# A change to a kernel

A Trainium2 kernel in raw Bass. Each change is traced through the code before it is run; then its result is given, and at the end why.

## The inputs

From the reference program:

~~~python
D_MODEL = 2048
BATCH = 1
SEQ = 256
DEPTH = 1
SSM_EXPAND = 2
D_INNER = SSM_EXPAND * D_MODEL
SSM_HEAD_DIM = 64
SSM_HEADS = D_INNER // SSM_HEAD_DIM
SSM_GROUPS = 8
SSM_STATE = 128
SSM_CONV = 4
SSM_CHUNK = 128
SSM_GN = SSM_GROUPS * SSM_STATE
SSM_CONV_DIM = D_INNER + 2 * SSM_GN
ATTN_HEADS = 32
ATTN_KV_HEADS = 4
ATTN_HEAD_DIM = 64
ATTN_GROUP = ATTN_HEADS // ATTN_KV_HEADS
ATTN_WIDTH = ATTN_HEADS * ATTN_HEAD_DIM
KV_WIDTH = ATTN_KV_HEADS * ATTN_HEAD_DIM
WINDOW = 128
N_BRANCH = 2
D_FF = 5632
FFN_CONV = 3
NORM_EPS = 1e-5
IN_SPLITS = (D_INNER, D_INNER + SSM_CONV_DIM, D_INNER + SSM_CONV_DIM + SSM_HEADS,
             D_INNER + SSM_CONV_DIM + SSM_HEADS + ATTN_WIDTH,
             D_INNER + SSM_CONV_DIM + SSM_HEADS + ATTN_WIDTH + KV_WIDTH,
             D_INNER + SSM_CONV_DIM + SSM_HEADS + ATTN_WIDTH + 2 * KV_WIDTH)
IN_PROJ_DIM = D_INNER + SSM_CONV_DIM + SSM_HEADS + ATTN_WIDTH + 2 * KV_WIDTH + N_BRANCH * D_MODEL
def setup_inputs(seed: int = 0) -> dict:
    key = jax.random.key(seed)
    ks = jax.random.split(key, 20)
    f32 = jnp.float32
    L = DEPTH
    def nrm(k, shape, scale):
        return jax.random.normal(k, shape, f32) * scale
    dt0 = jnp.exp(jax.random.uniform(ks[5], (L, SSM_HEADS), f32, np.log(1e-3), np.log(1e-1)))
    dt_bias = dt0 + jnp.log(-jnp.expm1(-dt0))
    return {
        'x': nrm(ks[0], (BATCH, SEQ, D_MODEL), 1.0),
        'attn_norm_w': 1.0 + nrm(ks[1], (L, D_MODEL), 0.02),
        'w_in': nrm(ks[2], (L, D_MODEL, IN_PROJ_DIM), D_MODEL ** -0.5),
        'ssm_conv_w': nrm(ks[3], (L, SSM_CONV, SSM_CONV_DIM), SSM_CONV ** -0.5),
        'ssm_conv_b': nrm(ks[4], (L, SSM_CONV_DIM), 0.02),
        'dt_bias': dt_bias,
        'a_log': jnp.log(jax.random.uniform(ks[6], (L, SSM_HEADS), f32, 1.0, 16.0)),
        'd_skip': 1.0 + nrm(ks[7], (L, SSM_HEADS), 0.02),
        'ssm_norm_w': 1.0 + nrm(ks[8], (L, D_INNER), 0.02),
        'attn_sinks': nrm(ks[9], (L, ATTN_HEADS), 0.5),
        'w_ssm_out': nrm(ks[10], (L, D_INNER, D_MODEL), D_INNER ** -0.5),
        'w_attn_out': nrm(ks[11], (L, ATTN_WIDTH, D_MODEL), ATTN_WIDTH ** -0.5),
        'w_o': nrm(ks[12], (L, D_MODEL, D_MODEL), D_MODEL ** -0.5),
        'ffn_norm_w': 1.0 + nrm(ks[13], (L, D_MODEL), 0.02),
        'w_ffn_in': nrm(ks[14], (L, D_MODEL, 2 * D_FF), D_MODEL ** -0.5),
        'ffn_conv_w': nrm(ks[15], (L, FFN_CONV, D_FF), FFN_CONV ** -0.5),
        'ffn_conv_b': nrm(ks[16], (L, D_FF), 0.02),
        'w_ffn_out': nrm(ks[17], (L, D_FF, D_MODEL), D_FF ** -0.5),
        'final_norm_w': 1.0 + nrm(ks[18], (D_MODEL,), 0.02),
    }
def setup_inputs(seed=0):
    import zlib
    import numpy as np
    out = dict(_drawn_inputs(seed))
    spreads = {}
    factors = {'attn_norm_w': 3.119,
     'ssm_conv_b': 3.874,
     'd_skip': 64.0,
     'ssm_norm_w': 5.382,
     'attn_sinks': 12.249,
     'ffn_norm_w': 3.886,
     'ffn_conv_b': 5.672,
     'final_norm_w': 8.07}
    for name, (base, spread) in spreads.items():
        noise = np.random.default_rng([zlib.crc32(name.encode()), seed]).standard_normal(out[name].shape)
        drawn = base * np.exp(spread * noise) if base else spread * noise
        out[name] = __import__('jax').numpy.asarray(drawn.astype(out[name].dtype))
    for name, factor in factors.items():
        out[name] = (out[name] * factor).astype(out[name].dtype)
    return out
~~~

## The kernel

This version passes the check below. Parts that the changes do not touch are left out, as marked.

~~~python
from contextlib import ExitStack
import concourse.bass as bass
from concourse import mybir
F32 = mybir.dt.float32
F32R = mybir.dt.float32r
ALU = mybir.AluOpType
ACT = mybir.ActivationFunctionType
AX = mybir.AxisListType
ds = bass.ds
P = 128
SEQ = 256
TT = SEQ // P
# ... lines 13 to 15 left out
SH, HD = 64, 64
G, NS = 8, 128
HG = SH // G
GW = DI // G
AH, KVH = 32, 4
# ... lines 21 to 69 left out
def build(nc, x, params, w_in, w_ssm, w_attn, w_o, w_fi, w_fo, fnorm, out):
# ... lines 71 to 74 left out
    with ExitStack() as ctx:
# ... lines 76 to 89 left out
        ident, top = place("ident", [P, P], top)
# ... lines 91 to 99 left out
        KB, NA, NSM = 1024, 48, DI // P
# ... lines 101 to 109 left out
        lg, a = place("lg", [P, 4, 2, 3 * P], region + 80 * KB)
        kcur, a = place("kcur", [P, SEQ], a)
        vcur, a = place("vcur", [P, TT, HD], a)
# ... lines 113 to 119 left out
        pT, a = place("pT", [P, 2, 2 * 3 * P], a)
# ... lines 121 to 141 left out
        triu = masks[:, 0, :]
        strict, a = place("strict", [P, P], a)
# ... lines 144 to 162 left out
        ps = ctx.enter_context(nc.psum_tensor("ps", [P, 8, 512], F32))
        A, B, M = 0, 2, 4
        def quarter_turned(i):
            if i == 3:
                return ps[:, M:M + 4, 0:SEQ]
            if i == 2:
                return acts[:, KD + 8:KD + 12, :]
            return ps[:, M + 2 * i:M + 2 * i + 2, :].rearrange("p b (c n) -> p (b c) n", c=2)
        def sem(name):
            return ctx.enter_context(nc.semaphore(name))
        raw_landed = [sem(f"raw_landed{i}") for i in range(SLOTS)]
        hi_ready, lo_ready, unit_used = sem("hi_ready"), sem("lo_ready"), sem("unit_used")
        pair_free = {A: sem("pair_a_free"), B: sem("pair_b_free")}
        x_landed = [sem(f"x_landed{j}") for j in range(4)]
        h1_landed = [sem(f"h1_landed{t}") for t in range(TT)]
        norm_landed, par_landed, fw_landed = sem("norm_landed"), sem("par_landed"), sem("fw_landed")
        ident_ready, consts_ready, squares_done = sem("ident_ready"), sem("consts_ready"), sem("squares_done")
        mean_ready, rstd_ready = sem("mean_ready"), sem("rstd_ready")
        panel_added, rb_ready, rt_turned = sem("panel_added"), sem("rb_ready"), sem("rt_turned")
        panel_turned = sem("panel_turned")
        norm_turned, uh_ready, u_ready = sem("norm_turned"), sem("uh_ready"), sem("u_ready")
        dt_abs, dt_exp, dt_done, dt_turned, dtt_ready = (sem("dt_abs"), sem("dt_exp"), sem("dt_done"),
                                                         sem("dt_turned"), sem("dtt_ready"))
        cum_done, acol_ready, cum_stored = sem("cum_done"), sem("acol_ready"), sem("cum_stored")
        k_turned, kdup_ready, k_cur, v_cur = sem("k_turned"), sem("kdup_ready"), sem("k_cur"), sem("v_cur")
        q_scaled = sem("q_scaled")
# ... lines 189 to 195 stand in the diff
        y_done, y_skipped, y_gated, y_squared = sem("y_done"), sem("y_skipped"), sem("y_gated"), sem("y_squared")
        y_summed, y_meaned, y_mean_ready, y_rstd = sem("y_summed"), sem("y_meaned"), sem("y_mean_ready"), sem("y_rstd")
        y_spread, y_rt, y_kept = sem("y_spread"), sem("y_rt"), sem("y_kept")
        ah_ready, al_ready = sem("ah_ready"), sem("al_ready")
        half_kept, cs_ready = sem("second_half_kept"), sem("cs_ready")
        sgs_ready, sga_ready = sem("sgs_ready"), sem("sga_ready")
        merged, m_turned, mh_ready, ml_ready = sem("merged"), sem("m_turned"), sem("mh_ready"), sem("ml_ready")
        gs_ready, fconv_first, fconv_done, gelu_ready = (
            sem("gs_ready"), sem("fconv_first"), sem("fconv_done"), sem("gelu_ready"))
        ht_ready, hh_ready, hl_ready = sem("ht_ready"), sem("hh_ready"), sem("hl_ready")
        tile0_done = sem("tile0_done")
        y_final, out_written = (sem("y_final_vector"), sem("y_final_scalar")), sem("out_written")
# ... lines 208 to 211 left out
        def _(sp):
# ... lines 213 to 252 left out
            def row_load(g):
                sp.dma_start(rows_b[:].rearrange("p h c n -> p (h c n)"),
                             cum_rows[g:g + 1, :].to_broadcast([P, HG * SEQ])).then_inc(rows_landed, 16)
# ... lines 256 to 286 left out
            sp.dma_start(fw[:], fnorm.to_broadcast([P, D])).then_inc(fw_landed, 16)
# ... lines 288 to 300 left out
        def _(po):
            po.memset(ident[:], 0.0)
            po.drain()
            po.affine_select(out=ident[:], in_=ident[:], compare_op=ALU.not_equal, fill=1.0,
                             base=0, pattern=[[-1, P]], channel_multiplier=1).then_inc(ident_ready, 1)
            po.memset(neghalf[:], -0.5)
            po.memset(inv_w[:], 1.0 / GW)
            po.memset(masks[:], 1.0)
            po.memset(strict[:], 1.0)
            for h in range(AH):
                po.memset(nslope[:, h:h + 1], -2.0 ** (-8.0 / AH * (h + 1)))
            po.iota(disti[:, 0:P], [[-1, P]], base=0, channel_multiplier=1)
            po.iota(disti[:, P:3 * P], [[-1, 2 * P]], base=P, channel_multiplier=1)
            po.drain()
            for i in (0, 2):
                po.affine_select(out=masks[:, i, :], in_=masks[:, i, :], compare_op=ALU.is_ge, fill=0.0,
                                 base=0, pattern=[[1, P]], channel_multiplier=-1)
            po.affine_select(out=strict[:], in_=strict[:], compare_op=ALU.is_ge, fill=0.0,
                             base=-1, pattern=[[-1, P]], channel_multiplier=1)
            po.tensor_copy(dist[:], disti[:])
            po.drain()
            po.affine_select(out=dist[:, 0:P], in_=dist[:, 0:P], compare_op=ALU.is_ge, fill=BIG,
                             base=0, pattern=[[-1, P]], channel_multiplier=1)
            po.affine_select(out=dist[:, P:3 * P], in_=dist[:, P:3 * P], compare_op=ALU.is_ge, fill=BIG,
                             base=P, pattern=[[-1, 2 * P]], channel_multiplier=1)
            po.drain()
            po.affine_select(out=dist[:, P:3 * P], in_=dist[:, P:3 * P], compare_op=ALU.is_ge, fill=BIG,
                             base=-1, pattern=[[1, 2 * P]], channel_multiplier=-1).then_inc(consts_ready, 1)
            def root(n, t0=0, t1=TT):
                po.wait_ge(mean_ready, n)
                po.tensor_tensor(rstd[:, t0:t1], ssum[:, t0:t1], neghalf[:, t0:t1], ALU.pow).then_inc(rstd_ready, 1)
            root(1)
            def y_root(k):
                po.wait_ge(y_mean_ready, k + 1)
                po.tensor_tensor(rstd[:], ssum[:], neghalf[:], ALU.pow).then_inc(y_rstd, 1)
            with po.Fori(0, G) as g:
                y_root(g)
            def k_static(h):
                po.tensor_copy(kcur[:], kdup[:, ds(h, 1), :].rearrange("p a n -> p (a n)")).then_inc(k_cur, 1)
            def v_static(h):
                po.tensor_copy(vcur[:], vtok[:, :, ds(h * HD, HD)]).then_inc(v_cur, 1)
            def q_scaled_in(j, pair, n):
# ... lines 343 to 360 stand in the diff
        @block.scalar
        def _(act):
            def hi_of(s, d):
                act.wait_ge(raw_landed[s % SLOTS], d * 4 + 16 * (s // SLOTS + 1))
                if s >= SLOTS:
                    act.wait_ge(unit_used, d + (s - SLOTS + 1))
                act.activation(hi[:, s % SLOTS, :], raw[:, s % SLOTS, :], ACT.Copy).then_inc(hi_ready, 1)
            def half_keep(pair, done):
                act.wait_ge(unit_used, done)
                act.activation(hb[:], ps[:, pair:pair + 2, SEQ:2 * SEQ], ACT.Copy).then_inc(half_kept, 1)
            def x_squares(t, j):
                for i in range(2):
                    act.wait_ge(x_landed[2 * j + i], 16 * TT)
                act.drain()
                return act.activation(xsq[:], x_tok[:, t, j * (D // 2):(j + 1) * (D // 2)], ACT.Square,
                                      accum_out=ss[:, t, j:j + 1])
            def tile_hi(name, base, k):
                act.wait_ge(norm_turned, base + k % (4 if base else KD) + 1)
                act.activation(uHL[:, k, 0, :], ps[:, M + k % 4, 0:SEQ], ACT.Identity,
# ... lines 380 to 399 left out
            act.activation(dt_hl[:, :, 0, :], raw[:, U_DT % SLOTS, :].rearrange("p (k n) -> p k n", n=SH),
                           ACT.Copy).then_inc(hi_ready, 1)
            def dt_keep():
                act.wait_ge(unit_used, U_DT + 1)
                act.activation(hb[0:SH, 0], ps[0:SH, M + 1, SEQ:2 * SEQ], ACT.Copy)
                act.activation(hb[0:SH, 1], ps[SH:P, M + 1, 0:SEQ], ACT.Copy).then_inc(half_kept, 1)
            def dt_exps():
                act.wait_ge(dt_abs, 1)
                act.wait_ge(par_landed, 16)
                act.activation(dtw[:, 1, :], dtw[:, 1, :], ACT.Exp, scale=-1.0)
                act.activation(dtw[:, 7, 0:1], par[0:SH, PC["a_log"]:PC["a_log"] + 1], ACT.Exp).then_inc(dt_exp, 1)
            def att_exps(h, i):
# ... lines 412 to 426 stand in the diff
                               ps[:, M + 3, SEQ:2 * SEQ], ACT.Copy).then_inc(attn_out, 1)
            def att_side(h, u, older=True, newer=True):
                if u == 1 and older:
                    att_keep(h - 1, 1)
                    att_turned(h - 1, 2)
                    att_exps(h - 1, 3)
                if u == 3:
                    if older:
                        att_keep(h - 1, 2)
                        att_turned(h - 1, 3)
                    if newer:
                        att_exps(h, 0)
                if u == 5:
                    if older:
                        att_keep(h - 1, 3)
                    if newer:
                        att_turned(h, 0)
                        att_exps(h, 1)
                if u == 7 and newer:
                    att_keep(h, 0)
                    att_turned(h, 1)
                    att_exps(h, 2)
            def conv_start(n, tiles):
                act.wait_ge(cs_ready, n)
                for i, (slot, ch) in enumerate(tiles):
                    act.activation(cv[:, slot, :], cs[:, i, :], ACT.Identity,
                                   scale=pcol("conv_w", ch * TAPS + (TAPS - 1)), bias=pcol("conv_b", ch)) \
                        .then_inc(conv_first, 1)
            def silu_conv(k):
                act.wait_ge(conv_done, k * 3 + 3)
                act.activation(sv[:].rearrange("p a n -> p (a n)"), cv[:].rearrange("p a n -> p (a n)"),
                               ACT.Silu).then_inc(sv_ready, 1)
# ... lines 459 to 461 left out
            def drops(k, c):
                if c == 0:
                    act.wait_ge(rows_landed, k * 16 + 16)
                for h in range(HG):
                    act.activation(dec[:, h, 2 * c, :], rows_b[:, h, c, :], ACT.Relu, scale=-1.0,
                                   bias=acol[:, c, ds(k * HG + h, 1)])
            def decays(k):
                act.drain()
                for c in (0, 2):
                    act.activation(dec[:, :, c, :], dec[:, :, c, :], ACT.Exp, scale=-1.0)
            def cross_decays(k):
                for h in range(HG):
                    last = act.activation(dec[:, h, 1, :], rows_b[:, h, 1, :], ACT.Exp,
                                          bias=acol[:, 2, ds(k * HG + h, 1)])
# ... lines 476 to 517 left out
            def keys_side(u):
# ... lines 519 to 532 left out
                if u == 5:
                    act.wait_ge(k_turned, 1)
                    act.activation(kdup[:].rearrange("p (a h) n -> p a (h n)", a=2), ps[:, M + 2:M + 4, :],
                                   ACT.Copy, scale=HD ** -0.5).then_inc(kdup_ready, 1)
                if u == 15:
                    act.wait_ge(cum_done, 1)
                    act.activation(acol[:].rearrange("p a n -> p (a n)"), ps[:, M + 1, 0:3 * SH], ACT.Copy)
                    act.activation(act_rows[:], ps[0:SH, M + 1, SEQ:2 * SEQ], ACT.Copy).then_inc(acol_ready, 1)
# ... lines 541 to 566 left out
            def q_block(h, body, older=True):
                for u in range(Q_UN):
                    hi_of(U_Q + u, h * Q_UN)
                    if u == 2 and older:
                        q_second(h)
                    if u == 6:
                        act.wait_ge(pair_free[A if older else B], h + J_Q)
                        half_keep(B, h * Q_UN + (U_Q + 4))
                    body(u)
            def first_head(u):
                if u == 3:
                    gate(sgs, A, U_X + X_UN, sgs_ready)
                if u == 7:
                    act.wait_ge(y_kept, G)
                att_side(0, u, older=False)
            q_block(0, first_head, older=False)
            def later_head(h, u):
                att_side(h, u)
                if u % 2 == 0:
                    c = ds(h * 16 + (2 * u - 16), 4)
                    act.activation(aHs[:, c, :], acts[:, c, :], ACT.Copy).then_inc(ah_ready, 1)
            with act.Fori(1, KVH - 1) as h:
# ... lines 589 to 594 left out
                    gate(sgs, A, d + U_M, sgs_ready)
            def attn_hi(i):
                act.activation(aHa[:, 4 * i:4 * i + 4, :], acts[:, NSM + 4 * i:NSM + 4 * i + 4, :],
                               ACT.Copy).then_inc(ah_ready, 1)
            for u in range(M_UN):
                hi_of(U_M + u, 0)
                if u == 2:
# ... lines 602 to 618 stand in the diff
                    hi_of(U_M + u, m * M_UN)
                    next_gate(m * M_UN, u)
                    merge_gates(m * M_UN, u)
            def merged_hi(i):
                act.wait_ge(m_turned, i + 1)
                act.activation(mH[:, 4 * i:4 * i + 4, :], quarter_turned(i), ACT.Copy).then_inc(mh_ready, 1)
            last = (M_IT - 1) * M_UN
            for u in range(M_UN - 8):
# ... lines 627 to 629 left out
                if u in (19, 21, 27):
                    merged_hi((19, 21, 27).index(u))
# ... lines 632 to 634 left out
            def square_panel(n, j):
                act.wait_ge(panel_added, n)
                for t in range(TT):
                    act.drain()
                    last = act.activation(sqo[:], h1[:, t, j * W5:(j + 1) * W5], ACT.Square, accum_out=ss[:, t, j:j + 1])
# ... lines 640 to 653 left out
            def gate_start(f):
                act.wait_ge(gs_ready, f + 1)
                for i in range(2):
                    act.activation(gv[:, i, :], gs[:, i, :], ACT.Identity,
                                   scale=pcol("ffn_conv_w", f * (2 * FTAPS) + (i * FTAPS + FTAPS - 1)),
                                   bias=pcol("ffn_conv_b", f * 2 + i)).then_inc(fconv_first, 1)
# ... lines 660 to 662 left out
            def h_hi(f):
                act.wait_ge(ht_ready, f + 1)
                act.activation(hH[:, ds(f * 2, 2), :], ht[:], ACT.Copy).then_inc(hh_ready, 1)
# ... lines 666 to 706 left out
            for t in range(TT):
                act.wait_ge(panel_added, 8 + t)
                act.drain()
                act.activation(sqo[:], h1[:, t, 3 * W5:D], ACT.Square, accum_out=ss[:, t, 3:4]).then_inc(squares_done, 1)
# ... lines 711 to 714 left out
        def _(ve):
# ... lines 716 to 719 left out
            def mean(n, t0=0, t1=TT):
                ve.tensor_reduce(ssum[:, t0:t1, None], ss[:, t0:t1, 0:n], op=ALU.add, axis=AX.X)
                ve.drain()
                ve.tensor_scalar(ssum[:, t0:t1], ssum[:, t0:t1], 1.0 / D, EPS, ALU.mult, ALU.add).then_inc(mean_ready, 1)
# ... lines 724 to 739 left out
            def spread(n):
                ve.wait_ge(rstd_ready, n)
                ve.tensor_copy(rb[:], rstd[:, :, None].to_broadcast([P, TT, P])).then_inc(rb_ready, 1)
            def take_rt(n):
                ve.wait_ge(rt_turned, n)
                ve.tensor_copy(rt[:], ps[:, M, 0:SEQ])
                ve.drain()
# ... lines 747 to 749 left out
            def scaled(dst, pair, n):
                halves(dst, pair, n)
                ve.drain()
# ... lines 753 to 757 left out
            ve.drain()
# ... lines 759 to 763 left out
            def dt_take():
# ... lines 765 to 767 left out
                ve.drain()
                ve.tensor_tensor(W(0), W(0), hb[0:SH, 1], ALU.add)
                ve.drain()
                ve.tensor_tensor(W(0), W(0), rt[0:SH, :], ALU.mult)
                ve.drain()
                ve.tensor_scalar(W(0), W(0), par[0:SH, PC["dt_bias"]:PC["dt_bias"] + 1], None, ALU.add)
                ve.drain()
# ... lines 775 to 777 left out
            def atanh_start():
                ve.wait_ge(dt_exp, 1)
                ve.tensor_scalar(W(3), W(1), 2.0, None, ALU.add)
                ve.drain()
                ve.reciprocal(W(4), W(3))
                ve.drain()
                ve.tensor_tensor(W(3), W(1), W(4), ALU.mult)
                ve.drain()
                ve.tensor_tensor(W(4), W(3), W(3), ALU.mult)
                ve.drain()
                ve.tensor_scalar(W(5), W(4), 1.0 / 17, None, ALU.mult)
                ve.drain()
            def atanh_terms(*ns):
                for n in ns:
                    ve.scalar_tensor_tensor(out=W(5), in0=W(5), scalar=1.0 / n, in1=W(4), op0=ALU.add, op1=ALU.mult)
                    ve.drain()
            def dt_end():
                ve.scalar_tensor_tensor(out=W(5), in0=W(5), scalar=1.0, in1=W(3), op0=ALU.add, op1=ALU.mult)
                ve.drain()
                ve.scalar_tensor_tensor(out=W(0), in0=W(5), scalar=2.0, in1=W(2), op0=ALU.mult, op1=ALU.add)
                ve.drain()
                ve.tensor_scalar(W(6), W(0), dtw[:, 7, 0:1], -1.0, ALU.mult, ALU.mult).then_inc(dt_done, 1)
            ve.wait_ge(consts_ready, 1)
            def dt_side(u):
# ... lines 802 to 812 left out
                if u == 13:
                    ve.wait_ge(dt_turned, 1)
                    ve.tensor_copy(dtt[:].rearrange("p a c n -> p (a c n)"), ps[:, M, 0:2 * TT * SH]).then_inc(dtt_ready, 1)
                if u == 17:
                    skips = par[:, PC["d_skip"]:PC["d_skip"] + SH].rearrange("p (i j) -> p i j", j=2)
                    for j in range(2):
                        r = slice(j * HD, (j + 1) * HD)
# ... lines 820 to 825 stand in the diff
                for j in range(2):
                    last = ve.scalar_tensor_tensor(out=lg[:, i, j, :], in0=dist[:],
                                                   scalar=nslope[:, ds(h * HK + (2 * i + j), 1)],
# ... lines 829 to 837 stand in the diff
                ve.drain()
                ve.tensor_scalar(S[:, 1, :], S[:, 4, :], -1.0, None, ALU.mult)
                ve.tensor_tensor(pairs(S[:, 2, :]), sink, pairs(S[:, 4, :]), ALU.subtract).then_inc(max_ready, 1)
            def att_probs(h, i):
                S = stat[:, i]
                ve.wait_ge(exps_done, h * 4 + (i + 1))
                ve.tensor_tensor(S[:, 4, :], S[:, 3, :], S[:, 2, :], ALU.add)
# ... lines 845 to 853 stand in the diff
                    att_probs(h - 1, 2 + u // 2)
                if u in (4, 6):
                    att_probs(h, u // 2 - 2)
            def att_side(h, u, older=True):
                if u == 0 and older:
                    att_logits(h - 1, 3)
                if u in (2, 4, 6):
# ... lines 861 to 863 left out
            def conv_rest(n0, tiles):
                ve.wait_ge(conv_first, n0 + 2)
                for tap in range(TAPS - 1):
                    sh = TAPS - 1 - tap
                    for i, (slot, ch) in enumerate(tiles):
                        last = ve.scalar_tensor_tensor(out=cv[:, slot, sh:SEQ], in0=cs[:, i, 0:SEQ - sh],
                                                       scalar=pcol("conv_w", ch * TAPS + tap), in1=cv[:, slot, sh:SEQ],
                                                       op0=ALU.mult, op1=ALU.add)
                        if tap == TAPS - 2 and i == 1:
                            last.then_inc(conv_done, 1)
                    ve.drain()
# ... lines 875 to 903 left out
            def ssd_blocks(k, half):
# ... lines 905 to 908 left out
                ve.tensor_tensor(d, d, m, ALU.mult).then_inc(g_ready, 1)
# ... lines 910 to 916 left out
            def ssd_gate(k):
                ve.wait_ge(sz_ready, k + 1)
                ve.tensor_tensor(y[:], y[:], szb[:], ALU.mult).then_inc(y_gated, 1)
# ... lines 920 to 923 left out
            def ssd_mean(k):
                ve.wait_ge(y_meaned, k + 1)
                ve.tensor_scalar(ssum[:], ps[:, M + 3, SEQ:SEQ + TT], EPS, None, ALU.add).then_inc(y_mean_ready, 1)
            def ssd_spread(k):
                ve.wait_ge(y_rstd, k + 1)
                ve.tensor_copy(rb[:], rstd[:, :, None].to_broadcast([P, TT, P])).then_inc(y_spread, 1)
# ... lines 930 to 937 left out
            def ssd_side(k, u, at=STEPS, older=True):
# ... lines 939 to 942 left out
                if u == at["inputs"]:
                    ve.drain()
                    ssd_inputs(k)
                    ve.drain()
# ... lines 947 to 950 left out
                if u == at["skip"]:
                    ssd_skip(k)
                    ve.drain()
# ... lines 954 to 987 left out
            for u in range(Q_UN):
                att_first(0, u, older=False)
# ... lines 990 to 993 left out
                att_side(0, u, older=False)
            with ve.Fori(1, KVH - 1) as h:
# ... lines 996 to 1004 left out
            def merge_ssm(m, d, u):
                if u == 18:
                    ve.wait_ge(unit_used, d + (U_M + 16))
                    ve.wait_ge(sgs_ready, m * TT + TT)
                    ve.tensor_tensor(mraw[:, :, ds(m * W5, W5)], ps[:, B:B + 2, :], sgs[:], ALU.mult) \
                        .then_inc(pair_free[B], 1)
            def merge_attn(m, done):
                ve.wait_ge(unit_used, done)
                ve.wait_ge(sga_ready, m * TT + TT)
                ve.tensor_tensor(sga[:], ps[:, B:B + 2, :], sga[:], ALU.mult).then_inc(pair_free[B], 1)
                ve.drain()
                ve.tensor_tensor(mraw[:, :, ds(m * W5, W5)], mraw[:, :, ds(m * W5, W5)], sga[:], ALU.add) \
                    .then_inc(merged, 1)
            for u in range(M_UN):
                if u < 8:
                    att_first(KVH - 1, u)
                elif u == 8:
                    att_probs(KVH - 1, 2)
                elif u == 10:
                    att_probs(KVH - 1, 3)
                lo_of(U_M + u, 0)
                if u < 8:
                    q_rest(KVH - 1, u)
                    att_side(KVH - 1, u)
# ... lines 1029 to 1036 stand in the diff
                    merge_attn(0, U_M + 32)
            def merged_turn(i, q, dst):
                if q == 0:
                    ve.drain()
                dst = dst.rearrange("p i (t n) -> p i t n", t=TT)
                src = mraw[q * B32:(q + 1) * B32, :, ds(i * W5, W5)].rearrange("p t (i n) -> p i t n", i=4)
                for j in range(P // B32):
# ... lines 1044 to 1060 left out
            for u in range(M_UN - 8):
                lo_of(U_M + u, last)
                merge_ssm(M_IT - 1, last, u)
                if u in (20, 22, 28):
                    merged_lo((20, 22, 28).index(u))
# ... lines 1066 to 1077 left out
            def panel_turn(j, q):
                dst = uT[:, 4 * j:4 * j + 4, 1, :].rearrange("p i (t n) -> p i t n", t=TT)
                src = h1[:, :, j * W5:(j + 1) * W5].rearrange("p t (i n) -> p i t n", i=4)
                if q == 0:
                    ve.drain()
# ... lines 1083 to 1117 left out
            def gate_rest(f):
                ve.wait_ge(fconv_first, f * 2 + 2)
                for tap in range(FTAPS - 1):
# ... lines 1121 to 1125 left out
                    if tap < FTAPS - 2:
                        ve.drain()
                last.then_inc(fconv_done, 1)
            def h_of(f):
                scaled(ht[:], B, f * 2 + (H_F + 2))
                ve.drain()
                ve.wait_ge(gelu_ready, f + 1)
                ve.tensor_tensor(ht[:], ht[:], gv[:], ALU.mult).then_inc(ht_ready, 1)
# ... lines 1134 to 1177 left out
            for t in range(TT):
# ... lines 1179 to 1183 left out
                ve.drain()
# ... lines 1185 to 1188 left out
                ve.tensor_scalar(yw[:, t, OUT_COLS[0]], yw[:, t, OUT_COLS[0]], rstd[:, t:t + 1], None,
                                 ALU.mult).then_inc(y_final[0], 1)
        @block.tensor
        def _(pe):
# ... lines 1193 to 1262 left out
            for k in range(KD):
                last = pe.matmul(ps[:, M + 1, :], dt_hl[:, k].rearrange("p a n -> p (a n)"),
# ... lines 1265 to 1267 left out
            def turn_dt():
                pe.wait_ge(dt_done, 1)
                for a, w in ((0, 0), (1, 6)):
                    for c in range(TT):
                        o = (a * TT + c) * SH
                        last = pe.transpose(ps[:, M, o:o + SH], dtw[:, w, c * P:(c + 1) * P], ident[0:SH, 0:SH])
                last.then_inc(dt_turned, 1)
            def turn_keys():
                pe.wait_ge(pair_free[B], 1)
                for h in range(KVH):
                    for t in range(TT):
                        o = (h % 2) * SEQ + t * P
                        src = ktok[:, t, h].rearrange("p a d -> p (a d)")
                        last = pe.transpose(ps[:, M + 2 + h // 2, o:o + P], src, ident[:])
                last.then_inc(k_turned, 1)
            def cumulate():
                pe.wait_ge(dtt_ready, 1)
                ad = [dtt[:, 1, c, :] for c in range(TT)]
                for i, (w, c) in enumerate(((triu, 0), (triu, 1), (strict[:], 0))):
                    pe.matmul(ps[:, M + 1, i * SH:(i + 1) * SH], w, ad[c], start=True, stop=True)
                for c in range(TT):
                    last = pe.matmul(ps[0:SH, M + 1, SEQ + c * P:SEQ + (c + 1) * P], ad[c], triu, start=True, stop=True)
                last.then_inc(cum_done, 1)
            def first_head(h):
                return isinstance(h, int) and h == 0
            def scores(h, i):
                if i % 2 == 0:
                    pe.wait_ge(q_scaled, h * 2 + (i // 2 + 1))
                if i == 0:
                    pe.wait_ge(k_cur, h + 1)
                if i or not first_head(h):
                    pe.wait_ge(logits_done, h * 4 + i)
                for blk, cols, keys in ((0, slice(0, P), slice(0, P)), (1, slice(P, 3 * P), slice(0, SEQ))):
                    for j in range(2):
                        r = slice(j * HD, j * HD + HD)
                        last = pe.matmul(ps[:, M + j, cols], qT[r, i, blk * P:(blk + 1) * P], kcur[r, keys],
                                         start=True, stop=True)
# ... lines 1305 to 1353 stand in the diff
                    pe.wait_ge(y_skipped, k)
                pe.matmul(ps[:, M, 0:2 * P], sv[:, 4, 0:P], sv[:, 5, :], start=True, stop=True)
                pe.matmul(ps[:, M, 2 * P:3 * P], sv[:, 4, P:SEQ], sv[:, 5, P:SEQ], start=True, stop=True)
                for c in range(TT):
                    for i in range(4):
                        last = pe.transpose(ps[:, M + 1 + c, i * P:(i + 1) * P], sv[:, i, c * P:(c + 1) * P], ident[:])
                last.then_inc(x_turned, 1)
            def y_of(k):
                for i in range(4):
                    if i % 2 == 0:
                        pe.wait_ge(g_ready, k * 2 + (1 + i // 2))
                    for j in range(2):
                        h, r = 2 * i + j, slice(j * HD, (j + 1) * HD)
                        out, c = ps[r, M + 1 + i // 2, (i % 2) * SEQ:(i % 2 + 1) * SEQ], slice(h * HD, (h + 1) * HD)
# ... lines 1368 to 1370 left out
            def mean_y(k):
                pe.wait_ge(y_summed, k + 1)
                for t in range(TT):
                    last = pe.matmul(ps[:, M + 3, SEQ + t:SEQ + t + 1], ysum[:, t * P:(t + 1) * P], inv_w[:, 0:1],
                                     start=True, stop=True)
                last.then_inc(y_meaned, 1)
            def turn_root(k):
                pe.wait_ge(y_spread, k + 1)
                for t in range(TT):
                    last = pe.transpose(ps[:, M + 3, t * P:(t + 1) * P], rb[:, t, :], ident[:])
                last.then_inc(y_rt, 1)
            def ssd_after(k, u, older=True, at=(2, 9, 16)):
                if u == 0 and older:
                    turn_root(k - 1)
                if u == at[0]:
                    turn_x(k, not older)
# ... lines 1387 to 1432 left out
            for u in range(Q_UN):
                att_before(0, u, older=False)
# ... lines 1435 to 1437 left out
            with pe.Fori(1, KVH - 1) as h:
# ... lines 1439 to 1442 left out
            def merge(d, m, u, first=False):
# ... lines 1444 to 1447 left out
                elif u == 16:
# ... lines 1449 to 1455 left out
                elif u < 24:
                    eighth(U_M + 16, d, u - 16, A)
                elif u < 32:
                    eighth(U_M + 24, d, u - 24, B, ATT)
                else:
                    eighth(U_M + 32, d, u - 32, A)
            for u in range(M_UN):
# ... lines 1463 to 1471 stand in the diff
                    pe.wait_ge(al_ready, u // 2 + 1)
                elif 24 <= u < 32:
                    pe.wait_ge(al_ready, (u - 24) // 2 + 9)
                merge(0, 0, u, first=True)
            with pe.Fori(1, M_IT - 1) as m:
                for u in range(M_UN):
                    merge(m * M_UN, m, u)
            def turn_merged(i):
                pe.wait_ge(merged, i + 1)
                pe.wait_ge(ml_ready, i)
                for k in range(4 * i, 4 * i + 4):
                    for t in range(TT):
                        last = pe.transpose(ps[:, M + k % 4, t * P:(t + 1) * P], mraw[:, t, k * P:(k + 1) * P], ident[:])
# ... lines 1485 to 1491 left out
            for j in range(4):
                if j == 0:
                    pe.wait_ge(sga_ready, TT * M_IT)
                elif j == 1:
# ... lines 1496 to 1566 left out
~~~

## The check

Each version is built for the chip and then run in the instruction-level simulator with its race detector on. The run must end, and the outputs must be finite and agree with the reference within bounds. A version can fail by a data race, a semaphore race, a deadlock, NaN or inf, wrong values, a read of memory that it has not written, or a refusal by the build. The simulator fills memory that was never written with NaN and refuses most reads of bytes that still belong to an earlier tile.

## Change 1, to the kernel above

~~~diff
--- before.py
+++ after.py
@@ -189,7 +189,7 @@
         scores_done, logits_done, max_ready = sem("scores_done"), sem("logits_done"), sem("max_ready")
         exps_done, probs_ready, probs_turned, pt_ready = (sem("exps_done"), sem("probs_ready"),
                                                           sem("probs_turned"), sem("pt_ready"))
-        pv_done, attn_out = sem("pv_done"), sem("attn_out")
+        pt_kept, pv_done, attn_out = sem("pt_kept"), sem("pv_done"), sem("attn_out")
         sv_ready, z_scaled, rows_landed, rows_used = sem("sv_ready"), sem("z_scaled"), sem("rows_landed"), sem("rows_used")
         conv_first, conv_done, sz_ready = sem("conv_first"), sem("conv_done"), sem("sz_ready")
         decay_ready, x_turned, g_ready = sem("decay_ready"), sem("x_turned"), sem("g_ready")
@@ -343,18 +343,31 @@
                 po.wait_ge(pair_free[pair], n)
                 q = qT[:, 2 * j:2 * j + 2, :]
                 po.tensor_tensor(q, q, rt[:, None, :].to_broadcast([P, 2, SEQ]), ALU.mult).then_inc(q_scaled, 1)
+            def att_masks(h, i):
+                po.wait_ge(pt_kept, h * 4 + (i + 1))
+                p = pT[:, i % 2].rearrange("p (j c n) -> p j c n", j=2, c=3)
+                po.tensor_tensor(p[:, :, 2, :], p[:, :, 1, :], triu[:, None, :].to_broadcast([P, 2, P]), ALU.mult)
+                po.tensor_tensor(p[:, :, 1, :], p[:, :, 1, :], strict[:, None, :].to_broadcast([P, 2, P]),
+                                 ALU.mult).then_inc(pt_ready, 1)
             po.wait_ge(kdup_ready, 1)
             k_static(0)
             v_static(0)
             q_scaled_in(0, A, J_X + 1)
             q_scaled_in(1, B, J_X + 1)
+            att_masks(0, 0)
             with po.Fori(1, KVH) as h:
                 q_scaled_in(0, B, h + J_Q)
+                att_masks(h - 1, 1)
                 po.wait_ge(scores_done, h * 4)
                 k_static(h)
+                att_masks(h - 1, 2)
                 q_scaled_in(1, A, h + J_Q)
+                att_masks(h - 1, 3)
                 po.wait_ge(pv_done, h * 4)
                 v_static(h)
+                att_masks(h, 0)
+            for i in range(1, 4):
+                att_masks(KVH - 1, i)
             root(2)
             root(3, 0, 1)
             root(4, 1, 2)
@@ -412,15 +425,15 @@
                 act.wait_ge(max_ready, h * 4 + (i + 1))
                 S = stat[:, i]
                 for j in range(2):
-                    act.activation(lg[:, i, j, 0:P], lg[:, i, j, 0:P], ACT.Exp, bias=S[:, 1, 2 * j:2 * j + 1],
-                                   accum_out=S[:, 3, 2 * j:2 * j + 1])
-                    act.activation(lg[:, i, j, P:3 * P], lg[:, i, j, P:3 * P], ACT.Exp, bias=S[:, 1, 2 * j + 1:2 * j + 2],
-                                   accum_out=S[:, 3, 2 * j + 1:2 * j + 2])
+                    for b in range(2):
+                        n = 2 * j + b
+                        act.activation(lg[:, i, j, b * P:(b + 1) * P], lg[:, i, j, b * P:(b + 1) * P], ACT.Exp,
+                                       bias=S[:, 1, n:n + 1], accum_out=S[:, 3, n:n + 1])
                 act.activation(S[:, 2, :], S[:, 2, :], ACT.Exp).then_inc(exps_done, 1)
             def att_turned(h, i):
                 act.wait_ge(probs_turned, h * 4 + (i + 1))
-                act.activation(pT[:, i % 2], ps[:, M + 2:M + 4, :].rearrange("p b n -> p (b n)")[:, 0:6 * P],
-                               ACT.Copy).then_inc(pt_ready, 1)
+                act.activation(pT[:, i % 2].rearrange("p (j n) -> p j n", j=2)[:, :, 0:2 * P],
+                               ps[:, M + 2, :].rearrange("p (j n) -> p j n", j=2), ACT.Copy).then_inc(pt_kept, 1)
             def att_keep(h, i):
                 act.wait_ge(pv_done, h * 4 + (i + 1))
                 act.activation(acts[:, ds(h * 4 + (NSM + i), 1), :].rearrange("p a n -> p (a n)"),
@@ -602,17 +615,13 @@
                     q_second(KVH - 1)
                 if u < 8:
                     att_side(KVH - 1, u)
-                elif u < 11:
+                elif u < 15:
                     att_side(KVH, u - 8, newer=False)
-                    if u > 8:
+                    if u in (9, 10):
                         attn_hi(u - 9)
-                elif u == 11:
-                    att_keep(KVH - 1, 2)
-                    att_turned(KVH - 1, 3)
-                    att_keep(KVH - 1, 3)
-                elif u < 14:
-                    act.drain()
-                    attn_hi(u - 10)
+                    if u in (12, 14):
+                        act.drain()
+                        attn_hi(u // 2 - 4)
                 merge_gates(0, u)
             with act.Fori(1, M_IT - 1) as m:
                 for u in range(M_UN):
@@ -820,6 +829,8 @@
                         ve.tensor_copy(dch[r, :, None], skips[r, :, j:j + 1])
             def pairs(t):
                 return t.rearrange("p (j b) -> p j b", b=2)
+            def packed(i):
+                return lg[:, i, :, 0:2 * P].rearrange("p j (b n) -> p j b n", b=2)
             def att_logits(h, i):
                 S = stat[:, i]
                 ve.wait_ge(scores_done, h * 4 + (i + 1))
@@ -829,9 +840,10 @@
                                                    in1=ps[:, M + j, 0:3 * P], op0=ALU.mult, op1=ALU.add)
                 last.then_inc(logits_done, 1)
                 ve.drain()
+                ve.tensor_tensor(lg[:, i, :, P:2 * P], lg[:, i, :, P:2 * P], lg[:, i, :, 2 * P:3 * P], ALU.max)
+                ve.drain()
                 mx = pairs(S[:, 0, :])
-                ve.tensor_reduce(mx[:, :, 0:1], lg[:, i, :, 0:P], op=ALU.max, axis=AX.X)
-                ve.tensor_reduce(mx[:, :, 1:2], lg[:, i, :, P:3 * P], op=ALU.max, axis=AX.X)
+                ve.tensor_reduce(mx[:, :, :, None], packed(i), op=ALU.max, axis=AX.X)
                 ve.drain()
                 sink = par[:, ds(h * HK + (PC["sinks"] + 2 * i), 2)][:, :, None].to_broadcast([P, 2, 2])
                 ve.tensor_tensor(pairs(S[:, 4, :]), mx, sink, ALU.max)
@@ -845,9 +857,7 @@
                 ve.drain()
                 ve.reciprocal(S[:, 5, :], S[:, 4, :])
                 ve.drain()
-                r = pairs(S[:, 5, :])
-                ve.tensor_tensor(lg[:, i, :, 0:P], lg[:, i, :, 0:P], r[:, :, 0:1].to_broadcast([P, 2, P]), ALU.mult)
-                ve.tensor_tensor(lg[:, i, :, P:3 * P], lg[:, i, :, P:3 * P], r[:, :, 1:2].to_broadcast([P, 2, 2 * P]),
+                ve.tensor_tensor(packed(i), packed(i), pairs(S[:, 5, :])[:, :, :, None].to_broadcast([P, 2, 2, P]),
                                  ALU.mult).then_inc(probs_ready, 1)
             def att_first(h, u, older=True):
                 if u in (0, 2) and older:
@@ -1029,8 +1039,8 @@
                 elif u == 8:
                     att_logits(KVH - 1, 3)
                 merge_ssm(0, 0, u)
-                if 10 <= u < 14:
-                    i = u - 10
+                if u in (10, 11, 13, 15):
+                    i = (10, 11, 13, 15).index(u)
                     c = slice(NSM + 4 * i, NSM + 4 * i + 4)
                     branch_lo(9 + i, aL[:, c, :], acts[:, c, :], aHa[:, 4 * i:4 * i + 4, :])
                 if u == 34:
@@ -1305,49 +1315,38 @@
                 last.then_inc(scores_done, 1)
             def turn_probs(h, i):
                 pe.wait_ge(probs_ready, h * 4 + (i + 1))
-                if i or not first_head(h):
-                    pe.wait_ge(attn_out, h * 4 + i)
-                else:
+                if i == 0 and first_head(h):
                     pe.wait_ge(y_kept, G)
                 for j in range(2):
-                    for c in range(3):
-                        o = (3 * j + c) * P
-                        last = pe.transpose(ps[:, M + 2 + o // 512, o % 512:o % 512 + P],
-                                            lg[:, i, j, c * P:(c + 1) * P], ident[:])
+                    for c in range(2):
+                        o = (2 * j + c) * P
+                        last = pe.transpose(ps[:, M + 2, o:o + P], lg[:, i, j, c * P:(c + 1) * P], ident[:])
                 last.then_inc(probs_turned, 1)
             def values(h, i):
                 pe.wait_ge(pt_ready, h * 4 + (i + 1))
                 if i == 0:
                     pe.wait_ge(v_cur, h + 1)
+                if i or not first_head(h):
+                    pe.wait_ge(attn_out, h * 4 + i)
                 for j in range(2):
                     r = slice(j * HD, j * HD + HD)
                     p = pT[:, i % 2, j * 3 * P:(j + 1) * 3 * P]
-                    pe.matmul(ps[r, M + 3, SEQ:2 * SEQ], vcur[:, 0, :], p[:, 0:SEQ], start=True, stop=False)
-                    last = pe.matmul(ps[r, M + 3, SEQ + P:2 * SEQ], vcur[:, 1, :], p[:, SEQ:3 * P], start=False, stop=True)
+                    out = ps[r, M + 3, SEQ:2 * SEQ]
+                    pe.matmul(out, vcur[:, 0, :], p[:, 0:SEQ], start=True, stop=False)
+                    last = pe.matmul(out[:, P:SEQ], vcur[:, 1, :], p[:, SEQ:3 * P], start=False, stop=True)
                 last.then_inc(pv_done, 1)
             def att_before(h, u, older=True):
-                if u == 0:
-                    if older:
-                        values(h - 1, 2)
-                    scores(h, 0)
+                if u % 2 == 0:
+                    scores(h, u // 2)
+                if u in (1, 3) and older:
+                    values(h - 1, 2 + u // 2)
                 if u == 1 and older:
                     turn_probs(h - 1, 3)
-                if u == 2:
-                    if older:
-                        values(h - 1, 3)
-                    scores(h, 1)
                 if u == 3:
                     turn_probs(h, 0)
-                if u == 4:
-                    values(h, 0)
-                    scores(h, 2)
-                if u == 5:
-                    turn_probs(h, 1)
-                if u == 6:
-                    values(h, 1)
-                    scores(h, 3)
-                if u == 7:
-                    turn_probs(h, 2)
+                if u in (5, 7):
+                    values(h, u // 2 - 2)
+                    turn_probs(h, u // 2 - 1)
             def turn_x(k, first=False):
                 pe.wait_ge(sv_ready, k + 1)
                 if not first:
@@ -1463,9 +1462,8 @@
                 if u < 16:
                     if u < 8:
                         att_before(KVH - 1, u)
-                    elif u == 8:
+                    elif u == 9:
                         values(KVH - 1, 2)
-                    elif u == 10:
                         turn_probs(KVH - 1, 3)
                     elif u == 11:
                         values(KVH - 1, 3)
~~~

### Trace

1. The diff hunk by hunk.
- Semaphores: adds `pt_kept`.
- Pool: adds `att_masks` (reads and writes `pT[:, i % 2]`, reads `triu`, `strict`; waits `pt_kept`, increments `pt_ready`) and places it among `q_scaled_in`, `k_static`, `v_static`.
- Scalar: `att_exps` exponentiates `lg` columns 0:2P only; `att_turned` copies bank M+2 into two thirds of `pT`; the merge-tail units move.
- Vector: a max folds `lg` columns 2P:3P into P:2P; one reduce and one multiply over `packed(i)`; `branch_lo` moves to u = 10, 11, 13, 15.
- Tensor: four transposes into M+2 instead of six into M+2 and M+3; the `attn_out` wait moves from `turn_probs` to `values`; the `att_before` order changes; the tail moves to u = 9 and 11.

2. Is folding by max the same arithmetic? For the second query chunk `dist[:, P:3 * P]` is 128 + p - n, and the last select (`base=-1, pattern=[[1, 2 * P]], channel_multiplier=-1`) keeps n > p; the earlier one keeps n <= 128 + p. First key block: valid for n > p; second: n' <= p. At column n exactly one block is valid and the other carries BIG times a negative slope. The max picks the valid logit, and each packed row holds its 128 keys.

3. Are the halves separated correctly after the transpose? Partition is key n, column is query p. `masks[:, 0, :]` keeps column - partition >= 0, so `triu` is 1 at n <= p: key chunk 1, stored in `p[:, :, 2, :]`. `strict` keeps partition - column - 1 >= 0, n > p: key chunk 0, in `p[:, :, 1, :]`. `values` multiplies `vcur[:, 0, :]` by columns 0:256 and `vcur[:, 1, :]` by 256:384 into `out[:, P:SEQ]`. The layout agrees.

4. Pool in `att_masks`: the first op reads block 1 and writes block 2; the second rewrites block 1 in place. There is no read after write between them, so the missing `po.drain()` leaves no stale input. The Trainium skill's GPSIMD page warns that cores run ahead of one another, but each core touches only its own 16 partitions here and takes its share in order. `pt_ready` sits on the second op, which completes only when all eight cores have finished it, each after its share of the first. `triu` and `strict` were written by Pool before drains. No PSUM operand appears.

5. Shapes. `packed(i)` is [128, 2, 2, 128] with steps 384, 128, 1: three free dims. The skill gives `tensor_tensor` three 3-D patterns with the partition count held apart, so this fits. The broadcast has steps 2, 1, 0. The reduce writes `mx[:, :, :, None]`, [128, 2, 2, 1], one maximum per (j, b), matching `n = 2 * j + b` in `att_exps`. The max waits behind a `ve.drain()` and is followed by another. Both its inputs start at partition 0. `att_turned` maps 512 columns of M+2 to [128, 2, 256]; transposes land at (2j + c) * 128, which matches.

6. `turn_probs` lost its `attn_out` wait: can it overwrite M+2 while Scalar still copies? Tensor order: u = 1 `values(h-1, 2)`, `turn_probs(h-1, 3)`; u = 3 `values(h-1, 3)`, `turn_probs(h, 0)`; u = 5 `values(h, 0)`, `turn_probs(h, 1)`; u = 7 `values(h, 1)`, `turn_probs(h, 2)`. Each turn follows the values of the previous i, which waited `pt_ready`, hence Pool, hence `pt_kept`, hence the copy. Head 0, i = 0 keeps `y_kept`. So ordered.

7. M+3: `values` writes columns 256:512, `att_keep` reads them. `values(h, i)` waits `attn_out >= h * 4 + i`; for (1, 0) that is 4, all four keeps of head 0. Turns no longer touch M+3, so a keep beside a turn is on another bank.

8. `pT` reuse: `att_turned(h, i)` overwrites slot i % 2, last read by `values(h, i-2)`. Scalar runs `att_keep` of i-1 before each turn copy: u = 5 keep(h-1, 3) then turned(h, 0); u = 7 keep(h, 0) then turned(h, 1); u = 1 keep(h-1, 1) then turned(h-1, 2). Its `pv_done` count covers i-2 and, through it, Pool's accesses.

9. Deadlock through Pool's fixed order? Block h = 1. Tensor u = 0 needs `k_cur` 2, behind `att_masks(0, 1)`; its `pt_kept` 2 comes from Scalar u = 7 of block 0, after the turn at Tensor u = 5. u = 1 needs `att_masks(0, 2)`, behind `scores_done` 4 (block 0, u = 6) and Scalar u = 1: reachable. u = 3 needs `att_masks(0, 3)`, behind `q_scaled_in(1, A, 1 + J_Q)`, whose pair was projected in block 0; Vector's unit for releasing A is not printed, but Scalar's `q_second` is at u = 2, before its u = 3. u = 5 needs `att_masks(1, 0)` behind `pv_done` 4 from u = 3.
u = 7 needs `att_masks(1, 1)`, behind pair B for head 2: `half_keep` at Scalar u = 6 waits for the first four units only, so Tensor is not needed past u = 6. No cycle in the printed lines. Block 2 repeats this with the `pt_kept`, `scores_done` and `pv_done` counts up by 4.

10. Tail. Tensor u = 9: `values(3, 2)` needs `pt_kept` 15 from Scalar u = 9 (`att_side(4, 1)`) and `attn_out` 14, from the keep just before. `turn_probs(3, 3)` needs `probs_ready` 16: Vector u = 10, placed ahead of `lo_of(U_M + 10)`, needing the exponentials of Scalar u = 9 and the logits of Vector u = 8. Tensor u = 11 needs `attn_out` 15 and the copy of Scalar u = 11. Scalar u = 13 keeps (3, 3); u = 14 drains and runs `attn_hi(3)`, as 14 // 2 - 4 = 3; u = 12 gives 2. Vector waits for 9..12 at 10, 11, 13, 15, after `attn_hi` at 9, 10, 12, 14. Tensor uses them from u = 24. Closed.

11. Lifetimes: `triu` and `strict` are now read through the attention tail. The lines that place neighbours after them, and any later overlay, are left out; this is not decidable from print. `lg` reuse is safe: `scores(h, i)` follows `turn_probs(h-1, i)` on the tensor queue, and Vector waits `scores_done`.

12. Forecast: a pass. The riskiest new access is the four-transpose overwrite of M+2 without `attn_out`, closed by `pe.wait_ge(pt_ready, h * 4 + (i + 1))` in the preceding `values`. The remaining doubt is an unseen overlay of the masks, then Pool's queue order.

Verdict before the run: it passes the check (chance of passing: 80 in 100).

### Result

The version passed the check. It also gave the right result on a Trainium2 chip.

## Why change 1 passed

A near version failed with a data race:

~~~text
PsumBankConflict: PSUM bank conflict (core 0): PE WRITE(ps) and the earlier Activation READ(ps) both use PSUM bank 7, partitions 0-31, and nothing orders them: the earlier instruction is Activation instruction #570 and engine PE is only synchronized with Activation instructions through #563.
Prior Instruction I-2979 : ACT Activation out=[dt.float32@acts_63_set:R[Activation_tmp_2977][[12288, 128], [1, 256]]] in=[dt.float32@ps_set+3584:[[4096, 128], [1, 256]], 0, 1, 0] func=ActivationFunctionType.Copy  update:S[attn_out]++1
[cut]
~~~

From that version to this one (the hunks that bear on the fault; 2 others are left out):

~~~diff
--- before.py
+++ after.py
@@ -438,17 +438,26 @@
                 act.wait_ge(pv_done, h * 4 + (i + 1))
                 act.activation(acts[:, ds(h * 4 + (NSM + i), 1), :].rearrange("p a n -> p (a n)"),
-                               ps[:, M + 3, (i % 2) * SEQ:(i % 2 + 1) * SEQ], ACT.Copy).then_inc(attn_out, 1)
+                               ps[:, M + 3, SEQ:2 * SEQ], ACT.Copy).then_inc(attn_out, 1)
             def att_side(h, u, older=True, newer=True):
-                if u in (0, 2, 4, 6) and older:
-                    att_keep(h - 1, u // 2)
-                if u in (1, 3) and older:
-                    att_turned(h - 1, 2 + u // 2)
                 if u == 1 and older:
+                    att_keep(h - 1, 1)
+                    att_turned(h - 1, 2)
                     att_exps(h - 1, 3)
-                if u == 3 and newer:
-                    att_exps(h, 0)
-                if u in (5, 7) and newer:
-                    att_turned(h, u // 2 - 2)
-                    att_exps(h, u // 2 - 1)
+                if u == 3:
+                    if older:
+                        att_keep(h - 1, 2)
+                        att_turned(h - 1, 3)
+                    if newer:
+                        att_exps(h, 0)
+                if u == 5:
+                    if older:
+                        att_keep(h - 1, 3)
+                    if newer:
+                        att_turned(h, 0)
+                        att_exps(h, 1)
+                if u == 7 and newer:
+                    att_keep(h, 0)
+                    att_turned(h, 1)
+                    att_exps(h, 2)
             def conv_start(n, tiles):
                 act.wait_ge(cs_ready, n)
@@ -1319,10 +1327,10 @@
                 if i == 0:
                     pe.wait_ge(v_cur, h + 1)
-                if i > 1 or not first_head(h):
-                    pe.wait_ge(attn_out, h * 4 + (i - 1))
+                if i or not first_head(h):
+                    pe.wait_ge(attn_out, h * 4 + i)
                 for j in range(2):
                     r = slice(j * HD, j * HD + HD)
                     p = pT[:, i % 2, j * 3 * P:(j + 1) * 3 * P]
-                    out = ps[r, M + 3, (i % 2) * SEQ:(i % 2 + 1) * SEQ]
+                    out = ps[r, M + 3, SEQ:2 * SEQ]
                     pe.matmul(out, vcur[:, 0, :], p[:, 0:SEQ], start=True, stop=False)
                     last = pe.matmul(out[:, P:SEQ], vcur[:, 1, :], p[:, SEQ:3 * P], start=False, stop=True)
~~~

The easiest place to break was bank 7, `M + 3` with M = 4, which `values` writes and `att_keep` reads. The passing `values` waits `pe.wait_ge(attn_out, h * 4 + i)` for every i except the first head's i = 0. All earlier keeps have therefore completed before its matmuls write the bank.

The near version alternated halves, `(i % 2) * SEQ:(i % 2 + 1) * SEQ`, and waited only for `h * 4 + (i - 1)`, so the keep of i - 1 could still be running. The prior instruction in its message is that keep: an Activation Copy reading 256 columns at `ps_set+3584` (7 x 512, the first half, even i) and incrementing `attn_out`. The PE writer is not named; likely it is `values` of the next, odd i, writing columns 256:512. PE was synchronized only through Activation #563, not #570.

The message names only the bank and partitions 0-31; the Trainium skill's PSUM page gives the rule: two engines conflict on one bank and quadrant even at disjoint columns. On a chip such an overlap raises `PSUM_COLLISION` and can give wrong data; the near version's chip run is not run.

Scalar's reorder puts each keep ahead of the next copy out of `M + 2`. The transposes stay in `M + 2`, so a turn beside a keep uses another bank.

The trace in hindsight. Step 7 decided it: it gave `values` the wait `attn_out >= h * 4 + i`, counted 4 for (1, 0), and put the turns on another bank. Recounts agree: `attn_out` 14 and 15 in the tail, `probs_ready` 16, `attn_hi(3)` at u = 14.

Step 12 named the `M + 2` overwrite as riskiest, while the near version failed on `M + 3`, which step 7 had closed. Step 11 left the placement of `triu` and `strict` open, and step 9 rested on unprinted Vector release lines; the simulator pass and the correct chip result show no fault there in those runs.

To carry over. When a PSUM bank is split into column halves so that one engine may write while another reads, check that the write still waits for the last read of the whole bank and quadrant, because disjoint columns do not separate the two engines.
